# A change to a kernel

A Trainium2 kernel in raw Bass. Each change is traced through the code before it is run; then its result is given, and at the end why.

## The inputs

From the reference program:

~~~python
D_MODEL = 1024
BATCH = 1
SEQ = 256
DEPTH = 2
N_A_LAYERS = DEPTH // 2
N_B_LAYERS = DEPTH - N_A_LAYERS
RET_HEADS = 4
RET_QK_DIM = D_MODEL // RET_HEADS
RET_V_DIM = 2 * RET_QK_DIM
RET_CHUNK = 128
RET_THETA = 10000.0
RET_IN_WIDTH = 2 * RET_HEADS * RET_QK_DIM + 2 * RET_HEADS * RET_V_DIM
DIFF_HEADS = 8
DIFF_HEAD_DIM = D_MODEL // (2 * DIFF_HEADS)
DIFF_V_DIM = 2 * DIFF_HEAD_DIM
ROPE_THETA = 500000.0
ROPE_DIM = DIFF_HEAD_DIM // 4
Q_BLOCK = 128
PEER_HEADS = 8
PEER_N_KEYS = 128
PEER_N_EXPERTS = PEER_N_KEYS * PEER_N_KEYS
PEER_KEY_DIM = 256
PEER_TOPK = 16
PEER_CHUNK = 128
DN_ALPHA = (2 * DEPTH) ** 0.25
DN_BETA = (8 * DEPTH) ** -0.25
LN_EPS = 1e-5
DEPTH_2 = 1
CHUNK = 64
D_A = D_MODEL // 2
N_A = 64
H_A = D_A // N_A
LORA_W = max(32, int(round(1.8 * D_A ** 0.5 / 32)) * 32)
LORA_A = max(32, int(round(1.8 * D_A ** 0.5 / 32)) * 32)
LORA_G = max(32, int(round(0.6 * D_A ** 0.8 / 32)) * 32)
LNX_EPS = 64e-5
D_B = D_MODEL // 2
HD_B = 64
def setup_inputs(seed=0):
    out = dict(first_inputs(seed))
    for name, value in second_inputs(seed + 1).items():
        if name != "x":
            out[name + "_2"] = value
    return out
def setup_inputs(seed=0):
    import zlib
    import numpy as np
    out = dict(_drawn_inputs(seed))
    spreads = {}
    factors = {'diff_subln_g': 6.605,
     'rwkv_w_up_2': 8.0,
     'rwkv_a0_2': 5.395,
     'rwkv_k_k_2': 4.751,
     'rwkv_k_a_2': 3.59,
     'rwkv_lnx_g_2': 4.011,
     'rwkv_lnx_b_2': 8.0,
     'fox_q_norm_2': 7.01,
     'fox_k_norm_2': 7.829,
     'ffn2_norm_2': 3.04}
    for name, (base, spread) in spreads.items():
        noise = np.random.default_rng([zlib.crc32(name.encode()), seed]).standard_normal(out[name].shape)
        drawn = base * np.exp(spread * noise) if base else spread * noise
        out[name] = __import__('jax').numpy.asarray(drawn.astype(out[name].dtype))
    for name, factor in factors.items():
        out[name] = (out[name] * factor).astype(out[name].dtype)
    return out
~~~

## The kernel

This version passes the check below. Parts that the changes do not touch are left out, as marked.

~~~python
import math
from contextlib import ExitStack
import numpy as np
import concourse.bass as bass
from concourse import mybir
F32 = mybir.dt.float32
U32 = mybir.dt.uint32
FR = mybir.dt.float32r
ALU = mybir.AluOpType
ACT = mybir.ActivationFunctionType
AX = mybir.AxisListType.X
T = 256
DM = 1024
UNIT = 1024
NR = 6
NH = 4
ALPHA = 4.0 ** 0.25
LN_EPS = 1e-5
# ... lines 19 to 34 left out
NCOL = _n
# ... lines 36 to 43 left out
NCON = _n
# ... lines 45 to 48 left out
    def add(name, idx, by="V"):
# ... lines 50 to 65 left out
    for half in range(2):
# ... lines 67 to 96 left out
TILE = {(name, idx): i for i, (name, idx, _) in enumerate(TILES)}
SPLIT = [i for i, (_, _, by) in enumerate(TILES) if by]
NTH = {i: m for m, i in enumerate(SPLIT)}
class Signal:
    def __init__(self, sem):
        self.sem, self.n, self.value = sem, 0, {}
    def done(self, ins, *name):
        ins.then_inc(self.sem, 1)
        self.n += 1
        if name:
            self.value[name] = self.n
    def also(self, *name):
        self.value[name] = self.n
# ... lines 110 to 117 left out
def as32(ap):
    return ap.bitcast(F32)
def program(nc, A, out):
    ctx = ExitStack()
    with ctx:
        def sb(name, n):
            return ctx.enter_context(nc.sbuf_tensor(name, [128, n], F32))
        def sem(name):
# ... lines 126 to 132 left out
        W, WF = both("W", 32768)
        ring, low_part = zip(*[both(f"ring{i}", UNIT) for i in range(NR)])
        hi = [sbr(f"hi{i}", UNIT) for i in range(NH)]
        xTt, xTr = both("xT", 4096)
        xt = sb("x", 2048)
        oht, ohr = both("oht", 2048)
        gbt = xTt[:, 0:2048]
        con = sb("con", NCON)
        col = sb("col", NCOL)
# ... lines 142 to 147 stand in the diff
        def C(name, w=None):
            return con[:, CON[name]:CON[name] + (w or CONW[name])]
        ident = C("ident")
# ... lines 151 to 153 left out
        def prow(r, n):
            return A["prow"][r:r + 1, 0:n].broadcast_to([128, n])
# ... lines 156 to 165 left out
            def parts(self, chunks, at=None):
                if at is not None:
                    self.top = at
                self.top = o = -(-self.top // 128) * 128
                self(chunks * 512)
                return WF[:, o:o + chunks * 512].rearrange("p (c t) -> p c t", c=chunks)
        mm = Signal(sem("s_matmul"))
        hid = Signal(sem("s_hi"))
        lo_v = Signal(sem("s_lo_vector"))
        lo_p = Signal(sem("s_lo_gpsimd"))
        act = Signal(sem("s_scalar"))
        dve = Signal(sem("s_vector"))
        pool = Signal(sem("s_gpsimd"))
        s_arrive = [sem(f"s_weight{i}") for i in range(NR)]
        s_keys = sem("s_keys")
        s_first = sem("s_first")
        s_aside = sem("s_aside")
        s_out = sem("s_out")
        load_sem = {}
        counting = [True]
        def at(signal, *name):
            return signal.sem, 0 if counting[0] else signal.value[name]
        def low(i):
            return at(lo_p if TILES[i][2] == "P" else lo_v, i)
        def arrived(i):
            return s_arrive[i % NR], 16 * (i // NR + 1)
        def loaded(name):
            return load_sem.get(name) or (s_out, 0)
        bank_of, held, before, emptied = {}, [None] * 8, {}, {}
        def ps(*name):
            return psum[bank_of[name]]
        def empties(signal, *name):
            emptied[name] = (signal.sem, signal.n)
# ... lines 199 to 223 left out
        D_lamt, D_lp, D_ls = a_(256), a_(128), a_(128)
# ... lines 225 to 230 left out
        for tt in range(2):
# ... lines 232 to 237 left out
        D_names = ("diff_q", "kv_k", "kv_v")
        a_ = Area()
        F_xs = a_(2048).rearrange("p (a d) -> p a d", a=2)
        F_hid = a_.parts(22)
        F_t1, F_t2, F_t3 = ([oht[:, o:o + 256], oht[:, o + 256:o + 512]] for o in (512, 1024, 1536))
        M_xs = F_xs
# ... lines 244 to 282 left out
        rs_mv = sm[:, 0:4].rearrange("p (a s) -> p a s", a=2)
        rs_st = sm[:, 4:28].rearrange("p (a h s) -> p a h s", a=2, h=2)
# ... lines 285 to 290 stand in the diff
            return z[:, g * 512:g * 512 + 512]
        def h2(z, g):
# ... lines 293 to 305 left out
        def j2(z):
            return z.rearrange("p (j t) -> p j t", j=2)
        def tok3(z, tt, c):
            return z[:, tt, c * 128:c * 128 + 128]
# ... lines 310 to 324 left out
        def tensor_program(pe):
            turn = {}
            def bank(*name, among=tuple(range(8))):
                k = turn.get(among, 0)
                turn[among] = k + 1
                b = among[k % len(among)]
                bank_of[name], before[name] = b, held[b]
                held[b] = name
                if before[name] is not None and not counting[0]:
# ... lines 334 to 347 stand in the diff
                    n = NTH[i] % NH
                    o = b[:, j * 256:j * 256 + 256]
                    pe.wait_ge(*low(i))
                    for k in range(8):
                        if first and j == 0 and k % 2 == 0:
                            pe.wait_ge(*at(dve, stage, "Tl", k))
                        h, l = hi[n][:, k * 128:k * 128 + 128], low_part[i % NR][:, k * 128:k * 128 + 128]
                        pe.matmul(o, h, xT[:, k, 0:256], start=k == 0, stop=False)
                        pe.matmul(o, h, xT[:, k, 256:512], start=False, stop=False)
                        ins = pe.matmul(o, l, xT[:, k, 0:256], start=False, stop=k == 7)
                    mm.done(ins, "eaten", i)
                    if j == 1:
                        mm.also(*name)
                    if behind is not None:
                        behind(j)
            def mat_n(tiles, stage, *name, among=tuple(range(8)), first=False):
                bs = [bank(*name, tt, among=among) for tt in range(2)]
                for q, i in enumerate(tiles):
                    n = NTH[i] % NH
                    pe.wait_ge(*low(i))
                    if first:
                        pe.wait_ge(*at(dve, stage, "Tl", 2 * q))
                    for k in range(2):
                        for tt in range(2):
                            kk = q * 2 + k
                            xh = xT[:, kk, tt * 128:tt * 128 + 128]
                            xl = xT[:, kk, 256 + tt * 128:256 + tt * 128 + 128]
                            h, l = hi[n][:, k * 512:k * 512 + 512], low_part[i % NR][:, k * 512:k * 512 + 512]
                            pe.matmul(bs[tt], xh, h, start=kk == 0, stop=False)
                            pe.matmul(bs[tt], xh, l, start=False, stop=False)
                            ins = pe.matmul(bs[tt], xl, h, start=False, stop=kk == 7)
                    mm.done(ins, "eaten", i)
                    if q < 3:
                        yield
                mm.also(*name)
            def row_part(b, v, i, q, first, last):
                n, tt, nh = NTH[i] % NH, q // 2, q % 2
# ... lines 385 to 392 left out
            def mat_out_steps(name, tiles, lhs, ready, among=tuple(range(8)), ahead=None, fine=False):
                bs = [bank(name, k, among=among) for k in range(4)]
# ... lines 395 to 409 left out
                    mm.done(ins, "eaten", tiles[k])
# ... lines 411 to 419 left out
                                mm.done(ins, "eaten", tiles[k])
                        mm.done(ins, name, "out", q)
                    mm.also("eaten", tiles[-1])
                mm.also(name, "out")
            def retention():
# ... lines 425 to 454 left out
                        parts(("ret", 3), lambda tt, c: R_yn[tt][:, c * 128:c * 128 + 128], 4)
# ... lines 456 to 464 stand in the diff
                pe.wait_ge(s_keys, 32 * (l + 1))
# ... lines 466 to 481 left out
                for i in range(0, 128, 2):
# ... lines 483 to 490 left out
                    mat_t([TILE["peer_u", l * 128 + i + j] for j in range(2)], None, "peer_u", l, i, among=B7,
                          behind=(lambda j: gate(g + j)) if 0 <= g < 64 else None)
                mat_out(("peer_v", l), [TILE["peer_v", l * 128 + i] for i in range(128)], lambda k: P_prep[:, k % 4, :],
# ... lines 494 to 503 stand in the diff
                    parts(name, lambda tt, c: tok3(D_nat[z], tt, c), nb * 4 + 4, among=LO4, first=nb * 4)
# ... lines 505 to 521 left out
                def outputs(tt, u, h):
# ... lines 523 to 525 left out
                    pe.wait_ge(*at(act, "diff_p", 2, h // 4, tt))
# ... lines 527 to 541 left out
                            scores(*w)
                def out_ahead(k):
# ... lines 544 to 550 stand in the diff
                turned(1, 0)
                def tiles_b():
# ... lines 553 to 561 left out
                output = mat_out_steps("diff_out", [TILE["diff_out", i] for i in range(8)], lambda k: D_oT[:, k, :],
                                       lambda k: [at(dve, "diff_oT", "Tl", k)] if k % 2 == 0 else [], among=HI4, ahead=out_ahead)
                def tiles_c():
# ... lines 565 to 569 left out
                    for _ in range(4):
                        next(output)
                        yield
                rounds(1, tiles_c())
# ... lines 574 to 586 stand in the diff
                    for j in range(4):
                        ins = pe.matmul(b[:, j * 128:j * 128 + 128], lhs(g * 4 + j), rhs(g * 4 + j), start=True, stop=True)
                    mm.done(ins, *name)
                def shift(i):
# ... lines 591 to 603 left out
                pe.wait_ge(*loaded("lora"))
# ... lines 605 to 801 left out
                bs = [bank("rw_out", q, among=RW) for q in range(2)]
# ... lines 803 to 824 left out
                def mixed(nh):
                    pe.wait_ge(*at(dve, "mixed", nh))
# ... lines 827 to 838 left out
        def scalar_program(a):
            todo = [0]
            def step(*args, name=(), **kw):
                a.wait_ge(act.sem, act.n)
                act.done(a.activation(*args, **kw), *name)
            def split(i):
                while todo[0] < len(SPLIT) and SPLIT[todo[0]] <= i:
                    m, j = todo[0], SPLIT[todo[0]]
                    a.wait_ge(*arrived(j))
                    if m >= NH:
                        a.wait_ge(*at(mm, "eaten", SPLIT[m - NH]))
                    hid.done(a.activation(hi[m % NH][:, :], ring[j % NR][:, :], ACT.Copy), j)
                    todo[0] += 1
            def parts(stage, nchunk, dst, gain=None, first=0):
                for c in range(first, nchunk, 2):
                    pv = j2(ps(stage, "T", c))
                    a.wait_ge(*at(mm, stage, "T", c))
                    if gain is None:
                        act.done(a.activation(dst[:, c:c + 2, 0:256], pv, ACT.Copy), stage, "Th", c)
                    else:
# ... lines 859 to 864 stand in the diff
                    act.done(a.activation(dst[:, c:c + 2, :], j2(ps(stage, "T", c)), ACT.Copy), stage, "Tn", c)
                    empties(act, stage, "T", c)
            def rms(stage, xs, after):
                for k in range(4):
                    tt, half = k // 2, slice(k % 2 * 512, k % 2 * 512 + 512)
                    a.wait_ge(*at(dve, *after, k))
                    act.done(a.activation(xs[:, tt, half], x[:, tt, half], ACT.Square, accum_out=rs_q[:, tt, k % 2:k % 2 + 1]),
                             "squares", stage, tt)
            def retention():
# ... lines 874 to 894 left out
                for i in range(16):
                    split(TILE["ret_out", i] + 2)
# ... lines 897 to 903 stand in the diff
                    for g in range(4):
# ... lines 905 to 907 left out
                def gelu(i):
                    a.wait_ge(*at(mm, "peer_u", l, i))
                    b = ps("peer_u", l, i)
# ... lines 911 to 913 left out
                def prep(k):
# ... lines 915 to 918 left out
                    if k >= 4:
                        a.wait_ge(*at(mm, "eaten", TILE["peer_v", l * 128 + k - 4]))
# ... lines 921 to 942 left out
            def softmax(name, s, p, kw, mx, ss):
                a.wait_ge(*at(dve, "max", *name))
                for m in range(2):
# ... lines 946 to 952 stand in the diff
                    for j in range(4):
                        split(TILE[D_names[z], nb * 4 + j] + 2)
                        if j < 3:
                            yield
                    for tt in range(2):
                        a.wait_ge(*at(mm, "diff_p", z, nb))
                        act.done(a.activation(D_nat[z][:, tt, nb * 512:nb * 512 + 512], ps("diff_p", z, nb, tt), ACT.Copy),
                                 "diff_p", z, nb, tt)
# ... lines 961 to 1027 left out
                    act.done(a.activation(F_t3[i % 2], ps("ffn", n, i)[:, 0:256], ACT.Silu), "silu", n, i)
# ... lines 1029 to 1042 left out
                        act.done(a.activation(M_P[:, p0 + j, :], ps("shift", i)[:, j * 256:j * 256 + 256], ACT.Identity,
                                              scale=pc("omu", p0 + j)), "shift", i)
# ... lines 1045 to 1138 left out
                    act.done(a.activation(dst[:, 2:4, :], j2(ps(name, "T", 2)), ACT.Copy, scale=pc(gain)), name, "Tn", 2)
# ... lines 1140 to 1233 left out
        def vector_program(v):
            todo = [0]
            def step(fn, *args, name=()):
                if dve.n:
                    v.wait_ge(dve.sem, dve.n)
                dve.done(fn(*args), *name)
            def tt_(out, a, b, op, name=()):
                step(v.tensor_tensor, out, a, b, op, name=name)
            def ts_(out, a, s1, s2, op0, op1=None, name=()):
                if s2 is None:
                    step(v.tensor_scalar, out, a, s1, None, op0, name=name)
                else:
                    step(v.tensor_scalar, out, a, s1, s2, op0, op1, name=name)
            def stt_(out, a, s, b, op0, op1, name=()):
                step(v.scalar_tensor_tensor, out, a, s, b, op0, op1, name=name)
# ... lines 1249 to 1257 left out
            def parts(stage, nchunk, dst, gain=None, first=0):
                for c in range(first, nchunk, 2):
                    pv = j2(ps(stage, "T", c))
                    v.wait_ge(*at(act, stage, "Th", c))
                    if gain is None:
                        tt_(dst[:, c:c + 2, 256:512], pv, as32(dst[:, c:c + 2, 0:256]), ALU.subtract, name=(stage, "Tl", c))
                    else:
                        for j in range(2):
                            stt_(dst[:, c + j, 256:512], pv[:, j, :], gain(c + j), as32(dst[:, c + j, 0:256]),
                                 ALU.mult, ALU.subtract, name=(stage, "Tl", c))
                    empties(dve, stage, "T", c)
            def natural(stage, nchunk, dst, first=0):
                for c in range(first, nchunk, 4):
                    v.wait_ge(*at(mm, stage, "T", c))
                    step(v.tensor_copy, dst[:, c:c + 2, :], j2(ps(stage, "T", c)), name=(stage, "Tn", c))
                    empties(dve, stage, "T", c)
# ... lines 1274 to 1280 stand in the diff
                        v.wait_ge(*at(mm, src, "out", tt * 2 + nh))
                        stt_(xv, xv, ALPHA, ps(src, tt * 2 + nh), ALU.mult, ALU.add)
                        empties(dve, src, tt * 2 + nh)
                        step(v.bn_stats, rs_st[:, tt, nh, :], xv)
                    step(v.bn_aggr, rs_mv[:, tt, :], rs_st[:, tt, :, :].rearrange("p h s -> p (h s)"))
                    ts_(rs_r[:, tt:tt + 1], rs_mv[:, tt, 1:2], 1.0, LN_EPS, ALU.mult, ALU.add, name=("var", "ln", l, i, tt))
                v.wait_ge(*loaded(("gb", l, i)))
                for tt in range(2):
                    stt_(x[:, tt, :], x[:, tt, :], rs_mv[:, tt, 0:1], gbt[:, 0:1024], ALU.subtract, ALU.mult)
                    if tt and between is not None:
                        between()
                    v.wait_ge(*at(pool, "rsqrt", "ln", l, i, tt))
                    for half in range(2):
                        xv, bv = x[:, tt, half * 512:half * 512 + 512], gbt[:, 1024 + half * 512:1536 + half * 512]
                        stt_(xv, xv, rs_r[:, tt:tt + 1], bv, ALU.mult, ALU.add, name=("norm", l, i, tt * 2 + half))
                dve.also("norm", l, i)
            def mean_square(stage, tt):
                v.wait_ge(*at(act, "squares", stage, tt))
                tt_(rs_s[:, tt:tt + 1], rs_q[:, tt, 0:1], rs_q[:, tt, 1:2], ALU.add)
                ts_(rs_r[:, tt:tt + 1], rs_s[:, tt:tt + 1], 1.0 / DM, RMS_EPS, ALU.mult, ALU.add, name=("var", "rms", stage, tt))
            def scaled(stage, xs, tt):
                v.wait_ge(*at(pool, "rsqrt", "rms", stage, tt))
# ... lines 1303 to 1305 left out
            def rms(stage, xs, added):
# ... lines 1307 to 1313 left out
            def ffn_added(n):
                def added(k):
                    xv = x[:, k // 2, k % 2 * 512:k % 2 * 512 + 512]
# ... lines 1317 to 1322 left out
            def mixer_added(k):
                xv = x[:, k // 2, k % 2 * 512:k % 2 * 512 + 512]
# ... lines 1325 to 1328 left out
            def retention():
                parts("x0", 8, xT)
                for h in range(4):
                    for z in range(2):
# ... lines 1333 to 1336 left out
                        v.wait_ge(*loaded("tables"))
# ... lines 1338 to 1361 left out
                        tt_(R_yn[tt], R_yn[tt], R_sg[tt], ALU.mult, name=("ret_yn", h))
                for i in range(15):
# ... lines 1364 to 1370 stand in the diff
                    v.wait_ge(*at(mm, "peer_pick", l, tt))
                    b = ps("peer_pick", l, tt)
# ... lines 1373 to 1375 left out
                for tt in range(2):
# ... lines 1377 to 1419 left out
                    tt_(P_picks[tt][2].rearrange("p (h k) -> p h k", h=8), e3, b3(P_rinv, [128, 8, 16], 2), ALU.mult,
# ... lines 1421 to 1427 stand in the diff
                        v.wait_ge(*at(mm, "peer_q", l, i - 1))
                        step(v.tensor_copy, P_qT[:, i - 1:i + 1, :], j2(ps("peer_q", l, i - 1)), name=("peer_q", l, i - 1))
                        empties(dve, "peer_q", l, i - 1)
# ... lines 1431 to 1446 left out
                def weigh(i):
                    v.wait_ge(*at(act, "gelu", l, i))
                    wi = W[:, i * 256:i * 256 + 512]
                    step(v.tensor_tensor, wi, wi, ps("peer_u", l, i), ALU.mult, name=("gelu", l, i))
                    empties(dve, "peer_u", l, i)
                def prep(k):
# ... lines 1453 to 1458 stand in the diff
                v.wait_ge(*at(act, "ones", l))
# ... lines 1460 to 1474 left out
                for k in range(127):
                    if k < 126:
# ... lines 1477 to 1483 stand in the diff
                    scaled(("ffn", 1), F_xs, 0)
                    mean_square(("ffn", 1), 1)
                    scaled(("ffn", 1), F_xs, 1)
            def softmax_in(name, pt, s, kw, mask, mx):
                v.wait_ge(*at(mm, *name))
                tt_(s[:, :, 0:kw], pt.rearrange("p (m k) -> p m k", m=2)[:, :, 0:kw], b3(mask, [128, 2, kw], 1), ALU.add)
# ... lines 1490 to 1496 stand in the diff
                tt_(lp, lv[:, :, 0, :], lv[:, :, 1, :], ALU.mult)
# ... lines 1498 to 1502 left out
                def tiles(z, nb, js):
# ... lines 1504 to 1507 left out
                def rope(z, nb):
                    w = D_nat[z][:, :, nb * 512:nb * 512 + 512].rearrange("p a (h d) -> p a h d", h=8)
                    x1, x2 = w[:, :, :, 0:8], w[:, :, :, 8:16]
                    v.wait_ge(*at(act, "diff_p", z, nb, 1))
# ... lines 1512 to 1522 left out
                def weights(tt, u, h):
                    s, p, a2, aT, mx, ss = D_hd[tt, u]
                    kw = 128 * (tt + 1)
                    v.wait_ge(*at(act, "exp", "diff", tt, h))
# ... lines 1527 to 1539 left out
                def norm(nb):
# ... lines 1541 to 1568 left out
                def tiles_c():
# ... lines 1570 to 1575 left out
                    for i in range(4):
                        split(TILE["diff_out", i] + 2)
                        yield
                rounds(1, tiles_c())
                norm(1)
# ... lines 1581 to 1587 stand in the diff
                parts(("ffn", n), 8, xT, lambda c: pc(f"ffn{n}", c))
                def cut(i):
# ... lines 1590 to 1598 left out
                    tt_(F_t2[u], ps("ffn", n, i)[:, 256:512], F_t3[u], ALU.mult, name=("gated_h", n, i))
# ... lines 1600 to 1603 left out
            def mixer():
# ... lines 1605 to 1635 left out
                        stt_(own, ps("shift", i)[:, j * 256:j * 256 + 255], pc("mu", p0 + j), own, ALU.mult, ALU.add, name=("shift", i))
# ... lines 1637 to 1654 left out
                    ts_(dst[:, 0:2, :], j2(ps(name, "T", 0)), pc(gain), None, ALU.mult, name=(name, "Tn", 0))
# ... lines 1656 to 1688 left out
                        stt_(c4(M_kn)[:, c + j, :], k_[:, c + j, :], pc("kk", c + j), ps("kk_all", c)[:, j * 256:j * 256 + 256],
                             ALU.mult, ALU.mult)
# ... lines 1691 to 1877 left out
                def mixed(k):
                    tt, nh = k // 2, k % 2 * 512
# ... lines 1880 to 1903 left out
            v.wait_ge(*loaded("final"))
            for tt in range(2):
                v.wait_ge(*at(pool, "rsqrt", "rms", "last", tt))
                for half in range(2):
                    xv, gv = x[:, tt, half * 512:half * 512 + 512], gbt[:, half * 512:half * 512 + 512]
# ... lines 1909 to 1911 left out
        def gpsimd_program(p):
            todo = [0]
            def load(name, pairs, first=()):
                if name not in load_sem:
                    load_sem[name] = (sem(f"s_load{len(load_sem)}"), 16 * len(pairs))
                for w in first:
                    p.wait_ge(*w)
                for o, a in pairs:
# ... lines 1920 to 1926 stand in the diff
                    if TILES[j][2] == "P":
                        p.wait_ge(*at(hid, j))
                        lo_p.done(p.tensor_tensor(low_part[j % NR][:, :], ring[j % NR][:, :], as32(hi[m % NH][:, :]), ALU.subtract), j)
                    todo[0] += 1
            def power(v, *name):
                mh = C("mhalf", 1)
                shape = list(v.shape)
                p.wait_ge(*at(dve, "var", *name))
                pool.done(p.tensor_tensor(v, v, mh.broadcast_to(shape) if len(shape) == 2 else b3(mh, shape, 1), ALU.pow),
                          "rsqrt", *name)
# ... lines 1937 to 1964 stand in the diff
            roots("rms", "mix")
            load("lora", [(M_upt[0:64, :], A["wup"]), (M_gpt[0:96, :], A["gup"])])
            load("fox", [(M_wf, A["in_f"])])
            load("masks", [(M_mkp, A["mtab"])])
            p.wait_ge(*at(dve, "mix", "Tl", 6))
# ... lines 1970 to 1979 left out
        def sync_program(sp):
            n = CONW["ident"]
            def aside(quarter):
                tt, half = quarter // 2, slice(quarter % 2 * 512, quarter % 2 * 512 + 512)
                return out[tt * 128:tt * 128 + 128, half], x[:, tt, half]
            sp.dma_start(con[:, 0:n], A["con"][:, 0:n]).then_inc(s_first, 16)
            for tt in range(2):
                sp.dma_start(x[:, tt, :], A["x"][tt * 128:tt * 128 + 128, :]).then_inc(s_first, 16)
            for i, (name, idx, _) in enumerate(TILES):
                if i >= NR:
                    j = i - NR
                    sp.wait_ge(*at(mm, "eaten", j))
                sp.dma_start(ring[i % NR][:, :], A[name][idx]).then_inc(s_arrive[i % NR], 16)
                if name == "in_fox" and idx < 4:
                    sp.wait_ge(*at(dve, "ffn", 1))
# ... lines 1995 to 1999 left out
                if name == "peer_q" and idx % 16 == 6:
                    l = idx // 16
                    sp.wait_ge(*at(mm, "eaten", TILE[("diff_out", 7) if l else ("ret_out", 15)]))
                    for j in range(2):
                        sp.dma_start(P_keys[:, j * UNIT:j * UNIT + UNIT], A["peer_k"][l * 2 + j]).then_inc(s_keys, 16)
# ... lines 2005 to 2028 left out
def constants():
    f = np.float32
    con = np.zeros((128, NCON), f)
# ... lines 2032 to 2047 left out
def tables():
# ... lines 2049 to 2063 left out
    rtab = np.concatenate([cos, sin, sin, cos] + ms, 1).astype(f)
# ... lines 2065 to 2074 left out
    mtab = np.concatenate([(o[:, :64] | o[:, 64:]).astype(f) for o in out[:1] * 2 + out[1:2] * 2 + out[2:]], 1)
    return rtab, mtab
def layout(v):
    f = np.float32
    con, ang, r2 = constants()
# ... lines 2080 to 2083 left out
    rtab, mtab = tables()
    w = v["ret_w_in"][0]
    qk, vg = [], []
# ... lines 2087 to 2092 stand in the diff
            prow[(l * 2 + i) * 2] = v["ln_g"][l, i]
            prow[(l * 2 + i) * 2 + 1] = v["ln_b"][l, i]
    prow[8] = v["final_norm_2"]
    prow[9, :256] = v["diff_lambda"][0].reshape(256)
    pcol = np.zeros((128, NCOL), f)
# ... lines 2098 to 2107 left out
    for name, key in (("w0", "rwkv_w0_2"), ("a0", "rwkv_a0_2"), ("kk", "rwkv_k_k_2"), ("ka", "rwkv_k_a_2"),
                      ("rk", "rwkv_r_k_2"), ("lg", "rwkv_lnx_g_2"), ("lb", "rwkv_lnx_b_2")):
# ... lines 2110 to 2112 left out
    for name, key in (("fq", "fox_q_norm_2"), ("fk", "fox_k_norm_2")):
# ... lines 2114 to 2118 left out
    shift = np.concatenate([tiles_t(win[:, :1536]), tiles_t(lo)])
# ... lines 2120 to 2122 left out
        selr[h, h] = 1.0
    def w13(a, b):
# ... lines 2125 to 2131 stand in the diff
        "peer_u": np.concatenate([tiles_t(v["peer_u"][l].T)
                                  for l in range(2)]),
        "peer_v": np.concatenate([tiles_o(v["peer_v"][l]) for l in range(2)]),
        "kv_k": tiles_n(v["kv_w"][:, :1024]), "kv_v": tiles_n(v["kv_w"][:, 1024:]),
        "diff_q": tiles_n(v["diff_w_q"][0]), "diff_out": tiles_o(v["diff_w_out"][0]),
# ... lines 2137 to 2156 left out
~~~

## The check

Each version is built for the chip and then run in the instruction-level simulator with its race detector on. The run must end, and the outputs must be finite and agree with the reference within bounds. A version can fail by a data race, a semaphore race, a deadlock, NaN or inf, wrong values, a read of memory that it has not written, or a refusal by the build. The simulator fills memory that was never written with NaN and refuses most reads of bytes that still belong to an earlier tile. The race detector takes semaphore waits and drains, with what follows from them, as order. Queue order serves between TensorE's matmuls and transposes, except in the row-tile case below; on another engine it does not order a compute instruction's write after an earlier compute instruction's read, whatever the distance. It also counts as data races, when nothing orders them, two engines on one PSUM bank and 32-partition quadrant, reads included; two matmuls from different row tiles of one tiling mode into one bank and quadrant; and two Pool instructions in which different Q7 cores both read or both write the same 16 partitions, the cores being counted from each operand's start partition. A wait on an engine's compute instruction covers its earlier compute instructions. Most reads of SBUF or PSUM bytes last written under another tensor's name are refused, padding included.

## Change 1, to the kernel above

~~~diff
--- before.py
+++ after.py
@@ -142,6 +142,7 @@
         sm = sb("small", 128)[:, :]
         selT = sb("selT", 768)
         fzt = sb("fzt", 256)
+        norm_cols = fzt[:, 0:64]
         xT = xTr[:, :].rearrange("p (c t) -> p c t", c=8)
         x = xt[:, :].rearrange("p (a d) -> p a d", a=2)
         psum = [ctx.enter_context(nc.psum_tensor(f"ps{i}", [128, 512], F32))[:, :] for i in range(8)]
@@ -285,6 +286,17 @@
         rs_r = sm[:, 30:32]
         rs_s = sm[:, 32:34]
         rs_q = sm[:, 36:40].rearrange("p (a h) -> p a h", a=2)
+        rs_m = sm[:, 34:36]
+        L_whole = W[:, 32768 - 2048:32768].rearrange("p (c t) -> p c t", c=8)
+        gb_aside = oht[:, :]
+        NEXT = {(0, 0): ("peer", 0), (0, 1): "diff", (1, 0): ("peer", 1)}
+        NORM_OF = {stage: li for li, stage in NEXT.items()}
+        BY_VECTOR = (0, 6)
+        def norm_gain(l, i, c):
+            o = (l * 2 + i) * 16 + c
+            return norm_cols[:, o:o + 1]
+        def norm_bias(l, i, c):
+            return norm_gain(l, i, c + 8)
         def c4(z):
             return z.rearrange("p (c t) -> p c t", c=4)
         def g4(z, g):
@@ -334,14 +346,70 @@
                     pe.wait_ge(*emptied[before[name]])
                 return psum[b]
             def parts(stage, src, nchunk, among=tuple(range(8)), first=0, ready=None):
-                for c in range(first, nchunk, 2):
-                    b = bank(stage, "T", c, among=among)
-                    if ready is not None:
-                        pe.wait_ge(*ready(c))
-                    for j in range(2):
+                if ready is None:
+                    for c in range(first, nchunk, 2):
+                        b = bank(stage, "T", c, among=among)
+                        for j in range(2):
+                            for tt in range(2):
+                                ins = pe.transpose(b[:, j * 256 + tt * 128:j * 256 + tt * 128 + 128], src(tt, c + j), ident)
+                        mm.done(ins, stage, "T", c)
+                    return
+                bs = {c: bank(stage, "T", c, among=among) for c in range(first, nchunk, 2)}
+                for tt in range(2):
+                    for c, b in bs.items():
+                        if c % 4 == 0:
+                            pe.wait_ge(*ready(tt, c // 4))
+                        for j in range(2):
+                            ins = pe.transpose(b[:, j * 256 + tt * 128:j * 256 + tt * 128 + 128], src(tt, c + j), ident)
+                        if tt:
+                            mm.done(ins, stage, "T", c)
+            def low_x(stage, c):
+                return at(dve if c in BY_VECTOR else pool, stage, "Tl", c)
+            def mat_t_new(tiles, stage, *name):
+                b = bank(*name)
+                n = [NTH[i] % NH for i in tiles]
+                for i in tiles:
+                    pe.wait_ge(*low(i))
+                for k in range(8):
+                    if k % 2 == 0:
+                        pe.wait_ge(*at(act, stage, "Th", k))
+                    for j, i in enumerate(tiles):
+                        o = b[:, j * 256:j * 256 + 256]
+                        pe.matmul(o, hi[n[j]][:, k * 128:k * 128 + 128], xT[:, k, 0:256], start=k + j == 0, stop=False,
+                                  skip_group_check=True)
+                        pe.matmul(o, low_part[i % NR][:, k * 128:k * 128 + 128], xT[:, k, 0:256], start=False, stop=False,
+                                  skip_group_check=True)
+                for k in range(8):
+                    pe.wait_ge(*low_x(stage, k))
+                    for j, i in enumerate(tiles):
+                        ins = pe.matmul(b[:, j * 256:j * 256 + 256], hi[n[j]][:, k * 128:k * 128 + 128], xT[:, k, 256:512],
+                                        start=False, stop=k == 7, skip_group_check=True)
+                        if k == 7:
+                            mm.done(ins, "eaten", i)
+                mm.also(*name)
+            def mat_n_new(tiles, stage, *name, among):
+                bs = [bank(*name, tt, among=among) for tt in range(2)]
+                def with_low(q):
+                    n = NTH[tiles[q]] % NH
+                    for kk in range(q * 2, q * 2 + 2):
+                        pe.wait_ge(*low_x(stage, kk))
                         for tt in range(2):
-                            ins = pe.transpose(b[:, j * 256 + tt * 128:j * 256 + tt * 128 + 128], src(tt, c + j), ident)
-                    mm.done(ins, stage, "T", c)
+                            ins = pe.matmul(bs[tt], xT[:, kk, 256 + tt * 128:256 + tt * 128 + 128],
+                                            hi[n][:, kk % 2 * 512:kk % 2 * 512 + 512], start=False, stop=kk == 7)
+                    mm.done(ins, "eaten", tiles[q])
+                for q, i in enumerate(tiles):
+                    n = NTH[i] % NH
+                    pe.wait_ge(*low(i))
+                    pe.wait_ge(*at(act, stage, "Th", 2 * q))
+                    for kk in range(q * 2, q * 2 + 2):
+                        for tt in range(2):
+                            xh = xT[:, kk, tt * 128:tt * 128 + 128]
+                            pe.matmul(bs[tt], xh, hi[n][:, kk % 2 * 512:kk % 2 * 512 + 512], start=kk == 0, stop=False)
+                            pe.matmul(bs[tt], xh, low_part[i % NR][:, kk % 2 * 512:kk % 2 * 512 + 512], start=False, stop=False)
+                    if q:
+                        with_low(q - 1)
+                with_low(3)
+                mm.also(*name)
             def mat_t(tiles, stage, *name, among=tuple(range(8)), first=False, behind=None):
                 b = bank(*name, among=among)
                 for j, i in enumerate(tiles):
@@ -456,9 +524,10 @@
                 mat_out("ret_out", [TILE["ret_out", i] for i in range(16)], lambda k: R_ygT[:, k, :],
                         lambda k: [at(dve, ("ret", k // 4), "Tl", 2)] if k % 4 == 0 else [], ahead=last_head)
             def peer(l):
-                parts(("peer", l), lambda tt, c: tok3(x, tt, c), 8, ready=lambda c: at(dve, "norm", l, 0, 3 if c else 2))
-                for i in range(0, 16, 2):
-                    mat_t([TILE["peer_q", l * 16 + i + j] for j in range(2)], ("peer", l), "peer_q", l, i, first=i == 0)
+                parts(("peer", l), lambda tt, c: tok3(x, tt, c), 8, ready=lambda tt, half: at(act, "normed", l, 0, tt, half))
+                mat_t_new([TILE["peer_q", l * 16 + j] for j in range(2)], ("peer", l), "peer_q", l, 0)
+                for i in range(2, 16, 2):
+                    mat_t([TILE["peer_q", l * 16 + i + j] for j in range(2)], ("peer", l), "peer_q", l, i)
                 B7 = tuple(range(7))
                 mm.done(pe.matmul(bank("peer_iota", l, among=(7,))[:, 0:128], ident, iota, start=True, stop=True), "peer_iota", l)
                 pe.wait_ge(*at(dve, "peer_q", l, 14))
@@ -494,10 +563,9 @@
                         lambda k: [at(dve, "prep", l, k)])
             def diff():
                 HI4, LO4 = (4, 5, 6, 7), (0, 1, 2, 3)
-                parts("diff", lambda tt, c: tok3(x, tt, c), 8, ready=lambda c: at(dve, "norm", 0, 1, 3 if c else 2))
+                parts("diff", lambda tt, c: tok3(x, tt, c), 8, ready=lambda tt, half: at(act, "normed", 0, 1, tt, half))
                 def group(z, nb):
-                    yield from mat_n([TILE[D_names[z], nb * 4 + j] for j in range(4)], "diff", "diff_p", z, nb,
-                                     first=z + nb == 0, among=HI4)
+                    yield from mat_n([TILE[D_names[z], nb * 4 + j] for j in range(4)], "diff", "diff_p", z, nb, among=HI4)
                 def turned(z, nb):
                     name = ("diff_q", "diff_k")[z]
                     pe.wait_ge(*at(dve, "diff_rope", z, nb))
@@ -544,7 +612,8 @@
                     if k == 4:
                         pe.wait_ge(*at(dve, "diff_norm", 1))
                         parts("diff_oT", lambda tt, c: tok3(D_o, tt, c), 8, among=LO4, first=4)
-                for z in range(3):
+                mat_n_new([TILE["diff_q", j] for j in range(4)], "diff", "diff_p", 0, 0, among=HI4)
+                for z in range(1, 3):
                     for _ in group(z, 0):
                         pass
                 turned(0, 0)
@@ -574,13 +643,14 @@
                 for _ in output:
                     pass
             def ffn(n):
-                parts(("ffn", n), lambda tt, c: tok3(F_xs, tt, c), 8, ready=lambda c: at(dve, "rms", ("ffn", n), 1, c // 4))
+                parts(("ffn", n), lambda tt, c: tok3(F_xs, tt, c), 8, among=tuple(range(8)) if n == 1 else (4, 5, 6, 7),
+                      ready=lambda tt, half: at(dve, "rms", ("ffn", n), tt, half))
                 for i in range(22):
                     mat_t([TILE[f"f{n}_13", 2 * i + j] for j in range(2)], ("ffn", n), "ffn", n, i, first=i == 0)
                 mat_out(("ffn_out", n), [TILE[f"f{n}_2", i] for i in range(22)], lambda k: F_hid[:, k, :],
                         lambda k: [at(dve, "hidden", n, k)])
             def mixer():
-                parts("mix", lambda tt, c: tok3(M_xs, tt, c), 8, ready=lambda c: at(dve, "rms", "mix", 1, c // 4))
+                parts("mix", lambda tt, c: tok3(M_xs, tt, c), 8, ready=lambda tt, half: at(dve, "rms", "mix", tt, half))
                 RW, FX, LATE = (0, 1, 2, 3), (4, 5, 6, 7), (4, 5, 6, 7)
                 def prod(name, lhs, rhs, g):
                     b = bank(*name, among=RW)
@@ -859,6 +929,20 @@
                         for j in range(2):
                             act.done(a.activation(dst[:, c + j, 0:256], pv[:, j, :], ACT.Identity, scale=gain(c + j)),
                                      stage, "Th", c)
+            def normed(l, i):
+                for tt in range(2):
+                    a.wait_ge(*at(pool, "shift", l, i, tt))
+                    for half in range(2):
+                        xv = x[:, tt, half * 512:half * 512 + 512]
+                        act.done(a.activation(xv, xv, ACT.Identity, scale=rs_r[:, tt:tt + 1], bias=rs_m[:, tt:tt + 1]),
+                                 "normed", l, i, tt, half)
+                a.wait_ge(*loaded("norm_cols"))
+                stage = NEXT[l, i]
+                for c in range(0, 8, 2):
+                    a.wait_ge(*at(mm, stage, "T", c))
+                    for j in range(2):
+                        act.done(a.activation(xT[:, c + j, 0:256], j2(ps(stage, "T", c))[:, j, :], ACT.Identity,
+                                              scale=norm_gain(l, i, c + j), bias=norm_bias(l, i, c + j)), stage, "Th", c)
             def natural(stage, nchunk, dst, first=0):
                 for c in range(first + 2, nchunk, 4):
                     a.wait_ge(*at(mm, stage, "T", c))
@@ -897,7 +981,7 @@
                     if i == 3:
                         parts(("ret", 3), 4, R_ygT[:, 12:16, :])
             def peer(l):
-                parts(("peer", l), 8, xT)
+                normed(l, 0)
                 for i in range(16):
                     split(TILE["peer_q", l * 16 + i] + 2)
                 for tt in range(2):
@@ -946,7 +1030,7 @@
                     act.done(a.activation(p[:, m, 0:kw], s[:, m, 0:kw], ACT.Exp, bias=mx[:, m:m + 1], scale=0.125,
                                           accum_out=ss[:, m:m + 1]), "exp", *name)
             def diff():
-                parts("diff", 8, xT)
+                normed(0, 1)
                 a.wait_ge(*at(dve, "lam_in"))
                 act.done(a.activation(D_ls[:, 2:4], D_ls[:, 0:2], ACT.Exp), "lam")
                 def group(z, nb):
@@ -1274,7 +1358,33 @@
             def rsqrt(outp, inp, scale, eps, *name):
                 ts_(outp, inp, scale, eps, ALU.mult, ALU.add, name=("var", *name))
                 v.wait_ge(*at(pool, "rsqrt", *name))
+            def low_parts(l, i):
+                stage = NEXT[l, i]
+                v.wait_ge(*loaded("norm_cols"))
+                for c in range(0, 8, 2):
+                    v.wait_ge(*at(mm, stage, "T", c))
+                    for j in range(2):
+                        ts_(L_whole[:, c + j, :], j2(ps(stage, "T", c))[:, j, :], norm_gain(l, i, c + j), norm_bias(l, i, c + j),
+                            ALU.mult, ALU.add, name=(stage, "whole", c + j))
+                    if c in BY_VECTOR:
+                        v.wait_ge(*at(act, stage, "Th", c))
+                        tt_(xT[:, c, 256:512], L_whole[:, c, :], as32(xT[:, c, 0:256]), ALU.subtract, name=(stage, "Tl", c))
+                for c in range(0, 8, 2):
+                    empties(dve, stage, "T", c)
+            def layer_norm_start(src, l, i):
+                if (l, i) != (0, 0):
+                    v.wait_ge(*at(pool, "natural", *((0, 0), (0, 1), (1, 0))[l * 2 + i - 1]))
+                for tt in range(2):
+                    for nh in range(2):
+                        xv = x[:, tt, nh * 512:nh * 512 + 512]
+                        v.wait_ge(*at(mm, src, "out", tt * 2 + nh))
+                        stt_(xv, xv, ALPHA, ps(src, tt * 2 + nh), ALU.mult, ALU.add)
+                        empties(dve, src, tt * 2 + nh)
+                        step(v.bn_stats, rs_st[:, tt, nh, :], xv)
+                    step(v.bn_aggr, rs_mv[:, tt, :], rs_st[:, tt, :, :].rearrange("p h s -> p (h s)"))
+                    ts_(rs_r[:, tt:tt + 1], rs_mv[:, tt, 1:2], 1.0, LN_EPS, ALU.mult, ALU.add, name=("var", "ln", l, i, tt))
             def layer_norm(src, l, i, between=None):
+                v.wait_ge(*at(pool, "natural", 1, 0))
                 for tt in range(2):
                     for nh in range(2):
                         xv = x[:, tt, nh * 512:nh * 512 + 512]
@@ -1364,7 +1474,7 @@
                     split(TILE["ret_out", i] + 2)
                     if i == 3:
                         parts(("ret", 3), 4, R_ygT[:, 12:16, :])
-                layer_norm("ret_out", 0, 0)
+                layer_norm_start("ret_out", 0, 0)
                 split(TILE["peer_q", 1])
             def topk(l):
                 def picked(tt):
@@ -1421,7 +1531,7 @@
                         name=("picks", l, tt))
                 picked(1)
             def peer(l):
-                parts(("peer", l), 8, xT)
+                low_parts(l, 0)
                 for i in range(16):
                     split(TILE["peer_q", l * 16 + i] + 2)
                     if i % 2:
@@ -1453,6 +1563,7 @@
                     v.wait_ge(*at(act, "prep", l, k))
                     hi_part = P_prep[:, k % 4, :]
                     dve.done(v.tensor_tensor(hi_part[:, 256:512], Wv[:, k, :], as32(hi_part[:, 0:256]), ALU.subtract), "prep", l, k)
+                v.wait_ge(*at(pool, "natural", l, 0))
                 one_hots(0)
                 one_hots(1)
                 step(v.memset, W[:, P_ONES[-1][1] * 256:], 1.0)
@@ -1477,7 +1588,7 @@
                         prep(k + 2)
                     split(TILE["peer_v", l * 128 + k] + 2)
                 if l == 0:
-                    layer_norm(("peer_v", l), l, 1)
+                    layer_norm_start(("peer_v", l), l, 1)
                     split(TILE["diff_q", 1])
                 else:
                     layer_norm(("peer_v", l), l, 1, between=lambda: mean_square(("ffn", 1), 0))
@@ -1490,7 +1601,7 @@
                 empties(dve, *name)
                 red_(mx, s[:, :, 0:kw], ALU.max)
             def diff():
-                parts("diff", 8, xT)
+                low_parts(0, 1)
                 v.wait_ge(*loaded("diff"))
                 lv = D_lamt.rearrange("p (a b n) -> p a b n", a=2, b=2)
                 lp = D_lp.rearrange("p (a n) -> p a n", a=2)
@@ -1581,7 +1692,7 @@
                 parts("diff_oT", 8, D_oT, lambda c: pc("dsub"), first=4)
                 for i in range(4, 7):
                     split(TILE["diff_out", i] + 2)
-                layer_norm("diff_out", 1, 0)
+                layer_norm_start("diff_out", 1, 0)
                 split(TILE["peer_q", 17])
             def ffn(n):
                 split(TILE[f"f{n}_13", 1])
@@ -1920,7 +2031,8 @@
                     p.dma_start(o, a).then_inc(load_sem[name][0], 16)
             def gains(l, i, *after):
                 r = (l * 2 + i) * 2
-                load(("gb", l, i), [(gbt[:, 0:1024], prow(r, 1024)), (gbt[:, 1024:2048], prow(r + 1, 1024))], [at(*after)])
+                to = gb_aside if (l, i) in NEXT else gbt
+                load(("gb", l, i), [(to[:, 0:1024], prow(r, 1024)), (to[:, 1024:2048], prow(r + 1, 1024))], [at(*after)])
             def split(i):
                 while todo[0] < len(SPLIT) and SPLIT[todo[0]] <= i:
                     m, j = todo[0], SPLIT[todo[0]]
@@ -1937,28 +2049,60 @@
             def roots(*name):
                 for tt in range(2):
                     power(rs_r[:, tt:tt + 1], *name, tt)
+            def norm_roots(l, i):
+                for tt in range(2):
+                    power(rs_r[:, tt:tt + 1], "ln", l, i, tt)
+                    p.wait_ge(pool.sem, pool.n)
+                    pool.done(p.tensor_scalar(rs_m[:, tt:tt + 1], rs_mv[:, tt, 0:1], rs_r[:, tt:tt + 1], -1.0, ALU.mult, ALU.mult),
+                              "shift", l, i, tt)
+            def low_parts(l, i):
+                stage = NEXT[l, i]
+                for c in range(8):
+                    if c not in BY_VECTOR:
+                        p.wait_ge(*at(act, stage, "Th", c // 2 * 2))
+                        p.wait_ge(*at(dve, stage, "whole", c))
+                        pool.done(p.tensor_tensor(xT[:, c, 256:512], L_whole[:, c, :], as32(xT[:, c, 0:256]), ALU.subtract),
+                                  stage, "Tl", c)
+            def natural(l, i):
+                p.wait_ge(*at(mm, NEXT[l, i], "T", 6))
+                p.wait_ge(*loaded(("gb", l, i)))
+                for o, op in ((0, ALU.mult), (1024, ALU.add)):
+                    for tt in range(2):
+                        if o:
+                            p.wait_ge(pool.sem, pool.n)
+                        pool.done(p.tensor_tensor(x[:, tt, :], x[:, tt, :], gb_aside[:, o:o + 1024], op), "natural", l, i)
             def peer(l):
+                low_parts(l, 0)
+                natural(l, 0)
                 for i in range(128):
                     split(TILE["peer_u", l * 128 + i] + 2)
-                gains(l, 1, mm, "peer_u", l, 126)
+                if l:
+                    gains(l, 1, mm, "peer_u", l, 126)
                 split(TILE["peer_v", l * 128 + 127] + 1)
-                roots("ln", l, 1)
+                if l:
+                    roots("ln", l, 1)
+                else:
+                    norm_roots(0, 1)
             n = CONW["ident"]
             load("first", [(con[:, n:], A["con"][:, n:]), (col[:, :], A["pcol"])])
             load("tables", [(tabs, A["rtab"])])
+            load("norm_cols", [(norm_cols, A["ncol"])])
             p.wait_ge(*loaded("first"))
             for h in range(4):
                 power(R_rr, "ret", h)
             gains(0, 0, act, "ret_g", 3, 1)
             split(TILE["peer_q", 0])
-            roots("ln", 0, 0)
+            norm_roots(0, 0)
             peer(0)
-            load("diff", [(D_lamt, prow(9, 256))], [at(dve, "norm", 0, 1)])
+            low_parts(0, 1)
+            load("diff", [(D_lamt, prow(9, 256))], [at(mm, "diff", "T", 6)])
+            gains(0, 1, mm, "diff", "T", 6)
+            natural(0, 1)
             power(D_rr[0], "diff", 0)
-            gains(1, 0, mm, "diff_p", 2, 1)
+            gains(1, 0, pool, "natural", 0, 1)
             power(D_rr[1], "diff", 1)
             split(TILE["peer_q", 16])
-            roots("ln", 1, 0)
+            norm_roots(1, 0)
             peer(1)
             roots("rms", ("ffn", 1))
             split(TILE["in_shift", 2 * SHIFT[0]])
@@ -2087,6 +2231,7 @@
     for h in range(4):
         qk += [tiles_t(w[:, h * 256:h * 256 + 256]), tiles_t(w[:, 1024 + h * 256:1280 + h * 256])]
         vg += [tiles_n(w[:, 2048 + h * 512:2560 + h * 512]), tiles_n(w[:, 4096 + h * 512:4608 + h * 512])]
+    ncol = np.concatenate([v[key][l, i].reshape(8, 128).T for l in range(2) for i in range(2) for key in ("ln_g", "ln_b")], 1).astype(f)
     prow = np.zeros((10, 1024), f)
     for l in range(2):
         for i in range(2):
@@ -2125,7 +2270,7 @@
         c = np.stack([a.reshape(1024, 22, 128), b.reshape(1024, 22, 128)], 2).reshape(1024, 5632)
         return tiles_t(c)
     return {
-        "con": con, "rtab": rtab, "mtab": mtab, "prow": prow, "pcol": pcol, "x": v["x"][0],
+        "con": con, "rtab": rtab, "mtab": mtab, "ncol": ncol, "prow": prow, "pcol": pcol, "x": v["x"][0],
         "ret_qk": np.concatenate(qk), "ret_vg": np.concatenate(vg), "ret_out": tiles_o(v["ret_w_out"][0]),
         "peer_q": np.concatenate([tiles_t(v["peer_w_q"][l]) for l in range(2)]),
         "peer_k": v["peer_subkeys"].reshape(2, 2, 8, 128, 128).transpose(0, 1, 4, 2, 3).reshape(4, 128, UNIT),
~~~

### Trace

1. The diff in order:
- `norm_cols = fzt[:, 0:64]`: a named slice of SBUF tensor fzt.
- `rs_m` takes sm columns 34 to 35. `L_whole` is W columns 30720 to 32767. `gb_aside` is oht. NEXT, BY_VECTOR and the gain/bias column helpers are added.
- PE `parts` gains a path that takes all banks first and transposes token half 0, then half 1. `low_x`, `mat_t_new` and `mat_n_new` are new.
- PE peer, diff, ffn and mixer use the new ready lambdas; ffn(2) and other n take banks 4 to 7.
- Scalar `normed` normalises x in place and writes the high halves of xT from PSUM with gain and bias.
- Vector `low_parts` writes L_whole from PSUM and the low halves for c = 0 and 6; `layer_norm_start` stops after the variance; `layer_norm` and peer get waits on pool "natural".
- Pool gets `norm_roots`, `low_parts`, `natural`, the ncol load and moved gains.
- Host: array ncol, 64 columns.

2. Columns. `norm_gain` uses o = (l*2+i)*16 + c and bias adds 8. For (0,0), gain is 0..7 and bias 8..15. For (1,0), gain is 32..39 and bias 40..47. Host `ncol` concatenates g then b, each `reshape(8, 128).T`, over l and i: 4 × 16 = 64. The columns agree. Both readers wait on `loaded("norm_cols")`.

3. Statistics for (0,0). Vector writes rs_mv and rs_r and signals "var". Pool `power` waits on it, signals, then `p.wait_ge(pool.sem, pool.n)` precedes the tensor_scalar giving -mean*rstd. Its operands are SBUF, with one pointer scalar and one immediate. ACT waits on "shift", so the rsqrt before it is covered too. x was last written by the vector `stt_` and read by bn_stats, both before "var" because `step` waits on every earlier vector instruction. ACT's in-place write to x is ordered.

4. PE transposes. `bs` takes four banks for c = 0, 2, 4, 6; each waits on the emptied entry of its previous holder. ret_out banks are emptied in `layer_norm_start`. At tt = 0, c = 0 waits on normed(0,0,0,0) and c = 4 on half 1; at tt = 1 the same for token half 1. `mm.done` comes only at tt = 1, so "T", c covers both halves of the bank, given TensorE queue order. x columns c*128 for c = 0..3 lie in half 0: consistent.

5. Who reads bank "T", 0 next? Scalar:
`a.wait_ge(*at(mm, stage, "T", c))`, then two activations reading `j2(ps(stage, "T", c))[:, j, :]`.
Vector:
`v.wait_ge(*at(mm, stage, "T", c))`, then two `ts_` reading the same `j2(ps(stage, "T", c))[:, j, :]`.
Both start on the same PE increment. Does anything put one after the other? The removed vector call was `parts(("peer", l), 8, xT)`, whose body waits on `at(act, stage, "Th", c)` before touching PSUM. In `low_parts` the wait on "Th" stands after the two `ts_`, and only for c in (0, 6). ACT waits nowhere in `normed` on "whole" or on any dve value. The pool "shift" it waits on precedes the transposes. So for c = 0 the four reads, ACT j = 0, 1 and DVE j = 0, 1, are mutually unordered.

6. Middle trip c = 2. Vector has passed "Th", 0, which covers ACT's reads of bank T0 only. ACT's reads of bank T2 come after that increment. Vector reads T2 after mm "T", 2. Unordered again. c = 4: vector has no later ACT wait, so also unordered. Last trip c = 6: the ts_ reads precede `v.wait_ge(*at(act, stage, "Th", 6))`; unordered. All 128 partitions are read, so all four quadrants overlap. Both are reads, but the Trainium skill's PSUM page says ScalarE-read with VectorE-read on one bank and quadrant raises PSUM_COLLISION and mostly returns wrong data, and the check counts reads as well. This is a bank conflict.

7. Could something earlier stop the run, such as a deadlock at peer(0)? `mat_t_new` waits `low` of peer_q 0 and 1: pool does `split(TILE["peer_q", 0])` before norm_roots, vector does `split(TILE["peer_q", 1])` after `layer_norm_start`, and ACT made the high parts in `split(TILE["ret_out", i] + 2)`, whose last value is peer_q 1. "Th" k comes from ACT, and `low_x` for 0 and 6 from vector. For 1 to 5 and 7, pool waits on "Th" and "whole", neither of which waits on the product. `layer_norm_start("ret_out", 0, 0)` skips the natural wait. No cycle.

8. Bank reuse after low_parts. `empties(dve, stage, "T", c)` is recorded after the loop, when vector has waited on ACT "Th", 6. That covers all ACT reads, so the next PE writer is safe. The conflict is only between the two readers.

9. mat_t_new accumulates two outputs in one bank: `start=k + j == 0` sets start only for j = 0, k = 0. The first matmul clears the bank's bits; the j = 1 columns then find clear bits and overwrite. This matches the one-start idiom for disjoint columns. `skip_group_check=True` is passed. mat_n_new uses separate banks per tt, start at kk = 0 and stop at kk = 7 in `with_low(3)`. Both are sound.

10. natural(l, i): pool waits on mm "T", 6, after all transposes of x and thus after ACT's writes. The add pass waits on the multiply pass. `one_hots` overwrites oht after `v.wait_ge(*at(pool, "natural", l, 0))`. The next residual write of x waits on natural in `layer_norm_start` and `layer_norm`. These close. The earlier users of oht and of W's last 2048 columns are in left-out lines and are not judged.

11. Weighing. The arithmetic and waits reached before peer(0) hold as far as printed. The first certain fault is in peer(0): ScalarE and VectorE both read each transpose bank with no order on any schedule, repeated for diff and peer(1). A race detector working from waits should report this whatever the timing. The forecast is a data race by PSUM bank conflict.

Verdict before the run: it fails with a data race (chance of passing: 3 in 100).

### Result

The version failed with a data race.

~~~text
PsumBankConflict: PSUM bank conflict (core 0): DVE READ(ps4) and the earlier Activation READ(ps4) both use PSUM bank 4, partitions 0-31, and nothing orders them: the earlier instruction is Activation instruction #100 and engine DVE is only synchronized with Activation instructions through #97.
Prior Instruction I-2712 : ACT Activation out=[dt.float32r@xT_r_56_set+512:[[4096, 128], [1, 256]]] in=[dt.float32@ps4_set+256:[[512, 128], [1, 256]], dt.float32@fzt_set+9:[[256, 128], [1, 1]], dt.float32@fzt_set+1:[[256, 128], [1, 1]], 0] func=ActivationFunctionType.Identity  update:S[s_scalar]++1
Current Instruction I-6991 : DVE TensorScalarPtr wait:S[s_vector]>=96 out=[dt.float32@W_set+30720:[[32768, 128], [1, 256]]] in=[dt.float32@ps4_set:[[512, 128], [1, 256]], dt.float32@fzt_set:[[256, 128], [1, 1]], dt.float32@fzt_set+8:[[256, 128], [1, 1]]] op0=AluOpType.mult reverse0=False op1=AluOpType.add reverse1=False apply_transpose=False is_tensor_scalar_addr=False is_scalar_tensor_tensor=False is_tensor_tensor_scan=False negate_second_output=False  update:S[s_vector]++1
~~~

## Trying a fix

Step 5 found it: Activation #100 is `normed`'s j = 1 read of bank 4 (`ps4_set+256`), DVE I-6991 is `low_parts`' first `ts_`. The order through #97 comes from mm "T", 0. Vector must wait on "Th", c before reading, every trip, as the old `parts` did.

~~~diff
--- before.py
+++ after.py
@@ -1363,10 +1363,9 @@
                 v.wait_ge(*loaded("norm_cols"))
                 for c in range(0, 8, 2):
-                    v.wait_ge(*at(mm, stage, "T", c))
+                    v.wait_ge(*at(act, stage, "Th", c))
                     for j in range(2):
                         ts_(L_whole[:, c + j, :], j2(ps(stage, "T", c))[:, j, :], norm_gain(l, i, c + j), norm_bias(l, i, c + j),
                             ALU.mult, ALU.add, name=(stage, "whole", c + j))
                     if c in BY_VECTOR:
-                        v.wait_ge(*at(act, stage, "Th", c))
                         tt_(xT[:, c, 256:512], L_whole[:, c, :], as32(xT[:, c, 0:256]), ALU.subtract, name=(stage, "Tl", c))
                 for c in range(0, 8, 2):
~~~

"Th", c takes the count of ACT's second read, and ACT itself waited on mm "T", c, so one wait orders vector after both engines for all four banks in all three uses. ACT waits on nothing from `low_parts` within `normed`, so no cycle arises, and no count changes. The remaining risk is a fault hidden behind this one: earlier or later users of oht, fzt and W's last columns stand in left-out lines. Chance of passing: 82 in 100.

The patched version passed the check.

The run confirms that the per-trip "Th" wait removes the conflict, and the risks that the forecast placed in left-out lines did not show; the patched version was not run on a chip. The patch cures the fault: it orders the real reads of all four banks. It gives up the overlap of ScalarE and VectorE on one bank, while ACT may still go on to the next. The "must" of the try is too strong: by the rule ACT could instead have waited on `(stage, "whole", c + 1)` before its reads, an order that was not run.

## Why change 1 failed

The check's text and the Trainium skill's PSUM page give the rule: two engines on one PSUM bank and 32-partition quadrant need an order, reads included. Before the change, vector `parts` waited on "Th", c ahead of its PSUM read. A chip is exposed too: the page's measurements of ScalarE-read against VectorE-read include disjoint columns.

The trace in hindsight. The forecast of a data race was right. Step 5 decided it; step 6 extends it to c = 2, 4, 6, which no separate run shows. One phrase in step 5 is false: "the four reads, ACT j = 0, 1 and DVE j = 0, 1, are mutually unordered". The two DVE reads are ordered, because `step` waits on `dve.n`; the four ACT/DVE cross pairs are the conflicting ones. Step 7's "whose last value is peer_q 1" rests on the left-out tile order, and step 10's "overwrites oht" on the left-out body of `one_hots`. The pass of the patched version bears out, for the simulator only, steps 7 and 9 on deadlock and bank accumulation, and settles the open reuse of oht, fzt and W.

To carry over. When a change lets two engines access one PSUM bank and 32-partition quadrant, reads included, check that waits or drains put one engine's accesses after the other's, in either order, for every loop value; a shared wait on the producing matmul orders neither reader against the other.
